# Two-layer block of RWKV, neighborhood and differential attention with modulated norms

A Trainium2 kernel in Tile, and a series of changes to it. Each change is traced through the code, then its result is given.

`run` goes through two layers over 512 token rows, 256 of which are output. `start` normalizes the rows, transposes them on TensorE, applies the modulation columns `A` and `B`, and splits each feature block into a high and a low float32r part that `mm3` multiplies in three products. The generators `rwkv` and `attn` are then woven with `fill`, which produces projections, gates and branch merges, before `outproj` and `residual` close the layer. SBUF and PSUM tiles come from tagged pools whose slots are granted in code order within a tag, and the tile framework places every semaphore. `keep_in_program_order` pins chosen instructions, such as the loads of `chunk` while `in_order` is set.

## The inputs

The reference program's inputs, by name, type and shape:

~~~text
x: float32 [1, 256, 1024]
c: float32 [1, 1024]
ctx: float32 [1, 256, 1024]
c_ctx: float32 [1024]
w_mod: float32 [2, 1024, 3072]
b_mod: float32 [2, 3072]
g_pre: float32 [2, 1024]
g_post: float32 [2, 1024]
w_in: float32 [2, 1024, 9472]
shift_mu: float32 [2, 2, 1792]
k_k: float32 [2, 512]
k_a: float32 [2, 512]
r_k: float32 [2, 8, 64]
w0: float32 [2, 2, 512]
w_up: float32 [2, 2, 64, 512]
a0: float32 [2, 2, 512]
a_up: float32 [2, 2, 64, 512]
ln_x_g: float32 [2, 512]
ln_x_b: float32 [2, 512]
rpb: float32 [2, 8, 15, 31]
lam_q: float32 [2, 2, 64]
lam_k: float32 [2, 2, 64]
diff_subln: float32 [2, 128]
w_branch: float32 [2, 3, 512, 1024]
w_out: float32 [2, 1024, 1024]
~~~

## The kernel

This version passes the check below. Parts that the changes do not touch are left out, as marked.

~~~python
import math
from contextlib import ExitStack
import numpy as np
import concourse.bass as bass
import concourse.tile as tile
from concourse import mybir
from concourse._compat import with_exitstack
F32 = mybir.dt.float32
F32R = mybir.dt.float32r
I32 = mybir.dt.int32
AF = mybir.ActivationFunctionType
ALU = mybir.AluOpType
AX = mybir.AxisListType
PSUM = bass.MemoryType.PSUM
DRAM = bass.MemoryType.DRAM
L = 2
NX = 256
T = 512
GN_EPS = 64e-5
SUBLN_EPS = 1e-5
RMS_EPS = 1e-6
NEG = -1e30
DECAY = math.exp(-0.5)
PCOL = {}
# ... lines 25 to 29 left out
NPC = _n
CCOL = {}
# ... lines 32 to 36 left out
NCC = _n
def _constants():
    p = np.arange(128)
    c = np.zeros((128, NCC), np.float32)
    def put(name, a):
        c[:, CCOL[name][0]:CCOL[name][1]] = a
# ... lines 43 to 62 left out
    cs = np.concatenate([np.tile(np.cos(ang), (2, 1)), np.tile(np.sin(ang), (2, 1))], 1)
    return c, cs
def _layout(x, c, ctx, c_ctx, w_mod, b_mod, g_pre, g_post, w_in, shift_mu, k_k, k_a, r_k,
            w0, w_up, a0, a_up, ln_x_g, ln_x_b, rpb, lam_q, lam_k, diff_subln, w_branch, w_out):
    A = np.asarray
    out = {}
    out["xt"] = np.concatenate([A(x)[0], A(ctx)[0]], 0)
    out["cv"] = np.stack([A(c)[0], A(c_ctx)], -1).reshape(8, 128, 2).transpose(1, 0, 2)
    def chunks(w, kc, nc_):
        l, r, cc = w.shape
        return w.reshape(l, r // (128 * kc), kc, 128, cc // nc_, nc_).transpose(0, 4, 1, 3, 2, 5)
# ... lines 74 to 81 left out
    def col(a):
        a = A(a).reshape(L, -1)
        return a.reshape(L, -1, 128).transpose(0, 2, 1)
# ... lines 85 to 90 left out
    b2 = np.broadcast_to(b2, (L, 2, 2, 32, 4, 128)).reshape(L, 128, 512)
    wide = lambda a: np.broadcast_to(a.reshape(L, 4, 1, 256), (L, 4, 32, 256)).reshape(L, 128, 256)
    out["rows"] = np.concatenate([b2, wide(bm[:, 2]), wide(A(g_post))], 2)
    out["lam"] = np.broadcast_to(
        np.concatenate([A(lam_q).reshape(L, 1, 128), A(lam_k).reshape(L, 1, 128)], 2), (L, 128, 256))
    twice = lambda w: np.concatenate([A(w).reshape(L, 2, 64, 2, 256).transpose(0, 3, 2, 1, 4)] * 2, 2)
    out["wup"], out["aup"] = twice(w_up), twice(a_up)
    ci = np.arange(64)
    cs = np.clip(ci - 8, 0, 48)
    ok = (ci[None] >= cs[:, None]) & (ci[None] < cs[:, None] + 16)
    ri = np.arange(4)
    dr = ri[None] - ri[:, None] + 7
    dc = np.clip(ci[None] - ci[:, None], -15, 15) + 15
    g = A(rpb)[:, :, dr[:, None, :, None], dc[None, :, None, :]]
    g = np.where(ok[None, None, None, :, None, :], g, np.float32(NEG))
    out["nb"] = g.reshape(L, 4, 2, 2, 128, 256).transpose(0, 3, 1, 4, 2, 5)
    out["cst"], out["cos"] = _constants()
    return {k: np.ascontiguousarray(v, dtype=np.float32) for k, v in out.items()}
NSLOT = 52
class K:
    def __init__(self, tc, io, out):
        self.tc, self.nc, self.io, self.out = tc, tc.nc, io, out
        self.n = 0
        self.have = {}
        self.in_order = False
        self.yl = [dict(inv=(59.8, 32.75), qq=(6, 9.66), step=(6, 6), na=(2.5, 1.19), diff=(0.8, 2.9),
                        A=(0, 0), B=(0, 4), G=(0, 0), C=(5.6, 7.2)),
                   dict(inv=(25.5, 54), qq=(6, 6.9), step=(6, 6), na=(0, 2.3), diff=(4.72, 8.12),
                        A=(0, 0), B=(0, 0), G=(0, 0), C=(8, 8))]
    def count(self):
        self.n += 1
        return self.n
    def slot(self, shape=(128, 512), dt=F32):
        self.n += 1
        return self.slab.tile(list(shape), dt, tag="k", name=f"k{self.n}")
    def small(self, w, dt=F32):
        self.n += 1
        return self.smp.tile([128, w], dt, tag=f"s{w}", bufs={1: 16, 8: 8}.get(w, 5), name=f"s{self.n}")
    def ps(self, tag, shape=(128, 512)):
        self.n += 1
        return self.psp.tile(list(shape), F32, tag=tag, bufs=self.psb.get(tag, 2), name=f"{tag}{self.n}")
    def act(self, out, in_, func=AF.Copy, **kw):
        return self.nc.scalar.activation(out=out, in_=in_, func=func, **kw)
    def dma(self, eng, out, in_):
        return eng.dma_start(out=out, in_=in_)
    def mset(self, eng, ap, v):
        return eng.memset(ap, v)
    def rcp(self, out, in_):
        return self.nc.vector.reciprocal(out=out, in_=in_)
    def cp(self, out, in_):
        return self.nc.vector.tensor_copy(out, in_)
    def red(self, out, in_, op, **kw):
        return self.nc.vector.tensor_reduce(out=out, in_=in_, axis=AX.X, op=op, **kw)
    def vtr(self, out, in_):
        return self.nc.vector.transpose(out=out, in_=in_)
    def tt(self, out, a, b, op, eng=None):
        return (eng or self.nc.vector).tensor_tensor(out=out, in0=a, in1=b, op=op)
    def ts(self, out, a, s1, s2=None, op0=ALU.mult, op1=None, eng=None):
        kw = dict(op1=op1) if op1 is not None else {}
        return (eng or self.nc.vector).tensor_scalar(out=out, in0=a, scalar1=s1, scalar2=s2, op0=op0, **kw)
    def stt(self, out, a, s, b, op0, op1):
        return self.nc.vector.scalar_tensor_tensor(out=out, in0=a, scalar=s, in1=b, op0=op0, op1=op1)
    def mm(self, out, lhsT, rhs, start=True, stop=True):
        return self.nc.tensor.matmul(out, lhsT=lhsT, rhs=rhs, start=start, stop=stop)
    def tr(self, out, in_):
        k = in_.shape[0]
        return self.nc.tensor.transpose(out, in_, self.ident[0:k, 0:k])
    def rsqrt(self, v, n, scale, eps, op=ALU.add, rows=128):
        a, b, y, t = (self.small(n) for _ in range(4))
        self.ts(a, v, scale, eps, ALU.mult, op)
        self.ts(y.bitcast(I32), a.bitcast(I32), -0.5, float(0x5F3759DF), ALU.mult, ALU.add)
        self.ts(b, a, -0.5 * 0.375 ** 3)
        self.tt(t, y, y, ALU.mult)
        self.tt(t, t, a, ALU.mult)
        self.stt(t, t, -10.0 / 3.0, t, ALU.add, ALU.mult)
        self.stt(y, t, 5.0, y, ALU.add, ALU.mult)
        self.tt(t, y, y, ALU.mult)
        self.tt(t, t, b, ALU.mult)
        self.stt(y, t, 1.5 * 0.375, y, ALU.add, ALU.mult)
        return y
    def chunk(self, ap, slab=False):
        self.n += 1
        w = self.slot() if slab else self.wr.tile([128, 512], F32, tag="wr", name=f"wr{self.n}")
        ins = self.dma(self.nc.sync, w, ap.rearrange("p a b -> p (a b)"))
        if self.in_order:
            self.tc.keep_in_program_order(ins)
        return w
    def split(self, ap):
        w = self.chunk(ap)
        h = self.wh.tile([128, 512], F32R, tag="wh", name=f"wh{self.n}")
        lo = self.wl.tile([128, 512], F32R, tag="wl", name=f"wl{self.n}")
        self.act(h, w)
        self.tt(lo, w, h.bitcast(F32), ALU.subtract)
        return (h.rearrange("p (a b) -> p a b", a=2), lo.rearrange("p (a b) -> p a b", a=2))
    def split_act(self, src, dhi, dlo, scale=None):
        if scale is None:
            self.act(dhi, src)
            self.tt(dlo, src, dhi.bitcast(F32), ALU.subtract)
        else:
            self.act(dhi, src, scale=scale)
            self.stt(dlo, src, scale, dhi.bitcast(F32), ALU.mult, ALU.subtract)
    def mm3(self, out, lh, rh, start, stop):
        self.mm(out, lh[0], rh[0], start, False)
        self.mm(out, lh[0], rh[1], False, False)
        self.mm(out, lh[1], rh[0], False, stop)
    def z_part(self, w, kh, p, j, c0, n):
        for k in range(2):
            kk = 2 * kh + k
            self.mm3(p[j], [a[:, k, 128 * j:128 * j + 128] for a in w],
                     [h[kk][:, c0:c0 + n] for h in self.h], kk == 0, kk == 7)
    def skewed(self, l, c, part, us):
        w = []
        for kh in range(4):
            w.append(self.split(self.io["wi"][l, c, kh]))
            part(w[kh], kh, 0)
            if kh:
# ... lines 207 to 209 left out
        part(w[3], 3, 1)
    def z_pair(self, l, c, c0, n):
        p = [self.ps("z", (128, n)) for _ in range(2)]
        yield from self.skewed(l, c, lambda w, kh, j: self.z_part(w, kh, p, j, c0, n), n * 0.0051)
        return p
    def z_tok(self, l, c, dst, off):
        p = [self.ps("z", (128, 2, 256)) for _ in range(2)]
        def part(w, kh, j):
            for t in range(2):
                for k in range(2):
                    kk = 2 * kh + k
                    c0 = 256 * j + 128 * t
                    self.mm3(p[j][:, t, :], [h[kk][:, c0:c0 + 128] for h in self.h],
                             [a[:, k, :] for a in w], kk == 0 and t == 0, kk == 7 and t == 1)
        yield from self.skewed(l, c, part, 2.6)
        for t in range(2):
            o = self.gs.tile([128, 2, 256], F32, tag="gs", name=f"gs{self.count()}_{t}")
            self.act(o, p[t])
            self.dma(self.nc.sync, dst[:, 2 * t:2 * t + 2, off:off + 256], o)
        yield 2.6
    def z_feat(self, l, c, n, dst, scale=1.0):
        p = yield from self.z_pair(l, c, 0, n)
        ts, store = self.stages(n)
        for j in range(2):
            self.act(ts[j], p[j], scale=scale)
        store(dst[:, :, :n])
        yield n * 0.0102
    def params(self, l):
        pc = self.par.tile([128, NPC], F32, tag="pc", bufs=2, name=f"pc{l}")
        self.dma(self.nc.gpsimd, pc, self.io["pc"][l])
        P = {k: pc[:, a:b] for k, (a, b) in PCOL.items()}
        P["dv"] = self.par.tile([128, 64], F32, tag="dv", bufs=2, name=f"dv{l}")
        return P
    def derived(self, l, P):
        d = P["dv"]
        late = self.tc.keep_in_program_order
        P["mu1"] = d[:, 0:14]
        late(self.tt(P["mu1"], P["mup"], P["mun"], ALU.add))
        late(self.ts(P["mu1"], P["mu1"], -1.0, 1.0, ALU.mult, ALU.add))
        P["kkh"] = d[:, 14:18]
        late(self.ts(P["kkh"], P["kk"], 0.5))
        P["ka2"] = d[:, 18:22]
        late(self.ts(P["ka2"], P["ka"], 0.5))
        P["ka1"] = d[:, 22:26]
        late(self.ts(P["ka1"], P["ka"], -0.5, 1.0, ALU.mult, ALU.add))
        P["a0h"] = d[:, 26:34]
        late(self.ts(P["a0h"], P["a0"], 0.5))
        P["w0h"] = d[:, 39:47]
        late(self.ts(P["w0h"], P["w0"], 0.5))
        li = 0.8 - 0.6 * math.exp(-0.3 * l)
        P["sub"] = d[:, 34:35]
        late(self.ts(P["sub"], P["subln"], 1.0 - li))
        lam = self.stage(256)
        self.dma(self.nc.gpsimd, lam, self.io["lam"][l])
        pr = lam[:, 0:128].rearrange("p (a b) -> p a b", a=2)
        late(self.tt(pr, pr, lam[:, 128:256].rearrange("p (a b) -> p a b", a=2), ALU.mult))
        e = d[:, 36:38]
        late(self.red(e, pr, ALU.add))
        self.act(e, e, AF.Exp)
        P["nlam"] = d[:, 38:39]
        late(self.tt(P["nlam"], d[:, 37:38], d[:, 36:37], ALU.subtract))
        late(self.ts(P["nlam"], P["nlam"], -li, None, ALU.add))
    def cvec(self):
        c = self.const.tile([128, 8, 2], F32, tag="cv", name="cv")
        th = self.const.tile([128, 8, 2], F32, tag="cvt", name="cvt")
        self.cs = self.const.tile([128, 8, 16, 2], F32, tag="cs", name="cs")
        self.dma(self.nc.sync, c, self.io["cv"])
        self.act(th, c, AF.Tanh, scale=0.5)
        self.stt(th, th, 1.0, c, ALU.add, ALU.mult)
        self.ts(self.cs, th.rearrange("p k (o s) -> p k o s", o=1).to_broadcast([128, 8, 16, 2]), 0.5)
    def mod_load(self, l, ws, n):
        for i in range(len(ws), min(n, 32)):
            ws.append(self.chunk(self.io["wm"][l, i // 8, i % 8], True))
    def mod_rows(self, l, P, ws):
        rows = self.slot()
        self.dma(self.nc.gpsimd, rows, self.io["rows"][l, :, 0:512])
        mp = self.ps("y", (128, 4, 128))
        A = self.par.tile([128, 2, 4, 2], F32, tag="mA", bufs=2, name=f"mA{l}")
        B = self.par.tile([128, 2, 4, 2], F32, tag="mB", bufs=2, name=f"mB{l}")
        gp = P["gpre"].rearrange("p (g q) -> p g q", q=2)
        P["A"], P["B"] = A.rearrange("p s g q -> p s (g q)"), B.rearrange("p s g q -> p s (g q)")
        for g in range(4):
            for k in range(8):
                for i in range(4):
                    ins = self.mm(mp[32 * i:32 * i + 32, g, :], self.cs[:, k].rearrange("p a b -> p (a b)"),
                                  ws[8 * g + k][:, 128 * i:128 * i + 128], k == 0, k == 7)
                    if l and g == k == i == 0:
                        self.tc.keep_in_program_order(ins)
                yield 0.3
            row = rows[:, 128 * g:128 * g + 128]
            self.tt(row, mp[:, g], row, ALU.add)
            tq = self.ps("z", (128, 2, 2, 32))
            self.tr(tq.rearrange("p a b c -> p (a b c)"), row)
            for s in range(2):
                self.stt(A[:, s, g], tq[:, 1, :, s], 1.0, gp[:, g], ALU.add, ALU.mult)
                self.act(B[:, s, g], tq[:, 0, :, s])
            self.have["mod", l, g] = True
            yield 0
    def mod_gate(self, l, P):
        mp = self.ps("y", (128, 256))
        for k in range(8):
            ws = [self.chunk(self.io["wg"][l, k, i]) for i in range(2)]
            for g in range(4):
                self.mm(mp[32 * g:32 * g + 32, :], self.cs[:, k].rearrange("p a b -> p (a b)"),
                        ws[g // 2][:, 256 * (g % 2):256 * (g % 2) + 256], k == 0, k == 7)
            yield 0.5
        row = self.stage(512)
        self.dma(self.nc.gpsimd, row, self.io["rows"][l, :, 512:1024])
        gt = self.par.tile([128, 256], F32, tag="gt", bufs=2, name=f"gt{l}")
        self.tt(gt, mp, row[:, 0:256], ALU.add)
        self.tt(gt, gt, row[:, 256:512], ALU.mult)
        for s in range(2):
            self.dma(self.nc.sync, self.td[l][:, s, :], gt[s:128:32, :])
    def gate_rows(self, l, s):
        G = [self.slot((128, 2, 256)) for _ in range(2)]
        for half in range(2):
            self.dma(self.nc.gpsimd, G[half],
                     self.td[l][2 * half:2 * half + 2, s, :].partition_broadcast(128))
        return [g.rearrange("p a b -> p (a b)") for g in G]
    def norm_rows(self, xs, inplace=False):
        ss = self.small(4)
        for t in range(2):
            for j in range(2):
                junk = self.stage(512)
                self.act(junk, xs[t][j], AF.Square, accum_out=ss[:, 2 * t + j:2 * t + j + 1])
        s2 = self.small(2)
        self.red(s2, ss.rearrange("p (t j) -> p t j", j=2), ALU.add)
        rs = self.rsqrt(s2, 2, 1.0 / 1024, RMS_EPS)
        hn = []
        for t in range(2):
            r = []
            for j in range(2):
                o = xs[t][j] if inplace else self.slot()
                if j == 0:
                    self.act(o, xs[t][j], AF.Copy, scale=rs[:, t:t + 1])
                else:
                    self.ts(o, xs[t][j], rs[:, t:t + 1])
                r.append(o)
            hn.append(r)
        return hn
    def turn_rows(self, hn, k, p):
        for t, h in enumerate(hn):
            ins = self.tr(p[:, 128 * t:128 * t + 128], h[k // 4][:, 128 * (k % 4):128 * (k % 4) + 128])
            if self.in_order and t == k == 0:
                self.tc.keep_in_program_order(ins)
    def h_new(self):
        self.h = ([self.slot(dt=F32R) for _ in range(8)], [self.slot(dt=F32R) for _ in range(8)])
    def start(self, l, P, xs, mod, ws, nr=T):
        self.in_order = l == 0
        self.mod_load(l, ws, 16)
        hn = self.norm_rows(xs[0:2], True) + self.norm_rows(xs[2:4], True)
        ht = []
        for _ in range(8 if l == 0 else 0):
            next(mod)
        for k in range(8):
            p = self.ps("b")
            self.turn_rows(hn, k, p)
            ht.append(self.slot())
            self.act(ht[k], p)
        self.h_new()
        chunks = (6, 2, 4)
        p = {}
        for g in range(5):
            while g < 4 and ("mod", l, g) not in self.have:
                next(mod, None)
            for i, c in enumerate(chunks if g else ()):
                if g == 1:
                    p[c] = [self.ps("zab"[i]) for _ in range(2)]
                w = self.split(self.io["wi"][l, c, g - 1])
                for j in range(2):
                    self.z_part(w, g - 1, p[c], j, 0, T)
            if g:
                self.mod_load(l, ws, 8 * g + 16)
            for k in (2 * g, 2 * g + 1) if g < 4 else ():
                for s in range(2):
                    c = slice(256 * s, 256 * s + 256)
                    self.ts(ht[k][:, c], ht[k][:, c], P["A"][:, s, k:k + 1], P["B"][:, s, k:k + 1], ALU.mult, ALU.add)
                self.split_act(ht[k], self.h[0][k], self.h[1][k])
        self.in_order = False
        self.now(mod)
        self.derived(l, P)
        self.rwkv_wa(l, P, p[6], 0, T)
        row = [self.rwkv_rows(l, P, 0, w, p[c], 0, T, True) for w, c in ((0, 2), (2, 4))]
        r = self.now(self.z_pair(l, 0, 0, nr))
        self.have["rx", l, 0] = True
        self.have["rz", l, 0] = row[0], self.rwkv_rows(l, P, 0, 1, r, 0, nr, nr == T) or [None, None], row[1]
    def stage(self, n):
        return self.gs.tile([128, n], F32, tag="gs", name=f"gs{self.count()}")
    def stages(self, n):
        if n <= 256:
            t = self.gs.tile([128, 2, n], F32, tag="gs", name=f"gs{self.count()}")
            return [t[:, 0, :], t[:, 1, :]], lambda dst: self.dma(self.nc.sync, dst, t)
        ts = [self.stage(n), self.stage(n)]
        def store(dst):
            for j in range(2):
                self.dma(self.nc.sync, dst[:, j, :], ts[j])
        return ts, store
    def pair_load(self, src, n, q=None):
        if n <= 256:
            t = self.slot((128, 2, n))
            self.dma(q or self.nc.gpsimd, t, src)
            return [t[:, 0, :], t[:, 1, :]]
        ts = [self.slot((128, n)) for _ in range(2)]
        for j in range(2):
            self.dma(q or self.nc.gpsimd, ts[j], src[:, j, :])
        return ts
    def shift(self, P, ps, j, n, o=None):
        if o is None:
            o = self.slot((128, n))
        self.act(o, ps, AF.Copy, scale=P["mu1"][:, j:j + 1])
        o3, p3 = (a.rearrange("p (s t) -> p s t", t=256) for a in (o, ps))
        self.stt(o3[:, :, 1:], p3[:, :, :-1], P["mup"][:, j:j + 1], o3[:, :, 1:], ALU.mult, ALU.add)
        self.stt(o3[:, :, :-1], p3[:, :, 1:], P["mun"][:, j:j + 1], o3[:, :, :-1], ALU.mult, ALU.add)
        return o
    def rwkv_wa(self, l, P, p, c0, n):
        wl, la = self.shift(P, p[0], 12, n), self.shift(P, p[1], 13, n)
        for s in range(c0 // 256, (c0 + n) // 256):
            c = slice(256 * s - c0, 256 * s - c0 + 256)
            t = self.slot((128, 256))
            self.act(t, wl[:, c], AF.Tanh)
            self.have["wa", l, s] = self.stacked(t), self.stacked(la[:, c])
    def stacked(self, x):
        o = self.slot((128, 2, 256), F32R)
        for d in range(2):
            h, w = slice(64 * d, 64 * d + 64), slice(64 - 64 * d, 128 - 64 * d)
            self.act(o[h, d], x[h])
            self.tt(o[w, d], x[h], o[h, d].bitcast(F32), ALU.subtract)
        return o
    def twin(self, ap):
        h, lo = self.slot((128, 2, 256), F32R), self.slot((128, 2, 256), F32R)
        w = self.wr.tile([128, 2, 256], F32, tag="wr", name=f"wr{self.count()}")
        self.dma(self.nc.gpsimd, w, ap)
        self.act(h, w)
        self.tt(lo, w, h.bitcast(F32), ALU.subtract, self.nc.gpsimd)
        return h, lo
    def lora(self, p, w, x, d, j):
        c = slice(128 * j, 128 * j + 128)
        self.mm(p, w[0][:, d, c], x[:, d], True, False)
        self.mm(p, w[1][:, d, c], x[:, d], False, True)
    def rwkv_rows(self, l, P, g, w, p, c0, n, keep=False):
        tile_ = lambda j: 2 * (2, 0, 4)[w] + 2 * g + j
        dst = self.rd[l][g][:, :, w, :]
        if not keep:
            ts, store = self.stages(n)
            for j in range(2):
                self.shift(P, p[j], tile_(j), n, ts[j])
            store(dst[:, :, c0:c0 + n])
            return None
        row = []
        for j in range(2):
            o = self.shift(P, p[j], tile_(j), n)
            if n > 256:
                self.dma(self.nc.gpsimd, dst[:, j, c0:c0 + n - 256], o[:, 0:n - 256])
            row.append(o[:, n - 256:n])
        return row
    def rwkv_z(self, l, P, g, c0, n, nr, keep=False):
        r = []
        for w, (c, m) in enumerate(((2 + g, n), (g, nr), (4 + g, n))):
# ... lines 468 to 477 left out
    def rwkv(self, l, P, last):
        nq = NX if last else T
        H = None
        for sg in range(2):
            H = yield from self.rwkv_seg(l, P, sg, sg == 1 or not last, H)
    def rwkv_seg(self, l, P, sg, wy, H):
# ... lines 484 to 487 left out
        e["PC"] = self.par.tile([128, 4, 8], F32, tag="PC", bufs=2, name=f"PC{self.n}")
        e["UV"] = [self.k4.tile([128, 2, 8, 64], F32, tag="k4", name=f"UV{self.n}_{n}") for n in range(4)]
        e["Lab"] = self.inv.tile([128, 32, 64], F32, tag="Lab", name=f"Lab{self.n}")
# ... lines 491 to 497 left out
        H, Y = yield from self.rwkv_steps(e, H)
# ... lines 499 to 565 left out
    def pair_scaled(self, e, i):
# ... lines 567 to 569 left out
        Pi = self.pi.tile([128, 2, 4, 65], F32, tag="pi", name=f"pi{self.n}")
# ... lines 571 to 582 left out
        AR = self.k4.tile([128, 2, 4, 128], F32, tag="k4", name=f"ar{self.n}")
        BK = self.k4.tile([128, 2, 4, 128], F32, tag="k4", name=f"bk{self.n}")
# ... lines 585 to 594 left out
    def pair_scores(self, e, i):
# ... lines 596 to 622 left out
        if wy:
            RS = self.slot((128, 2, 4, 64))
# ... lines 625 to 637 left out
    def rwkv_inv(self, e):
# ... lines 639 to 641 left out
        inv = lambda: self.inv.tile([128, 32, 32], F32, tag="X", bufs=3, name=f"X{self.count()}")
        X = inv()
# ... lines 644 to 653 left out
        for s in range(1, 31):
            m = 31 - s
            tmp = self.inv.tile([128, m, s], F32, tag="tmp", bufs=2, name=f"tmp{self.n}_{s}")
# ... lines 657 to 660 left out
        RA, RB = inv(), inv()
# ... lines 662 to 666 left out
        for hf in range(2):
            QQ = self.ps("a", (128, 16, 32))
            for k in range(16):
                for d in range(2):
                    rs, ra, cs = off(d)
                    N = RB if d == 0 else RA
# ... lines 673 to 677 left out
        for d in range(2):
            R = RA if d == 0 else RB
# ... lines 680 to 683 left out
        for hf in range(2):
            EE = self.ps("a", (128, 16, 32))
            for k in range(16):
                for d in range(2):
                    rs, ra, cs = off(d)
                    R = RA if d == 0 else RB
# ... lines 690 to 694 left out
    def rwkv_steps(self, e, H):
        wy, sg, Lab, UV, PC, S = e["wy"], e["sg"], e["Lab"], e["UV"], e["PC"], e["S"]
        half = lambda d: slice(64 * d, 64 * d + 64)
        Y = [self.slot((128, 8, 64)) for _ in range(2)] if wy else None
# ... lines 699 to 701 left out
        for n in range(4):
# ... lines 703 to 716 left out
            zs = self.k4.tile([128, 8, 64], F32, tag="k4", name=f"zs{self.n}_{n}")
# ... lines 718 to 725 left out
            if not (sg == 1 and n == 3):
# ... lines 727 to 730 left out
                Hn = self.st.tile([128, 8, 64], F32, tag="H", bufs=2, name=f"H{self.n}_{n}")
                pcb = PC[:, n].rearrange("p (h o) -> p h o", o=1).to_broadcast([128, 8, 64])
                src = hps
                if not first:
                    src = self.k4.tile([128, 8, 64], F32, tag="k4", name=f"ht{self.n}_{n}")
# ... lines 736 to 752 left out
            H = Hn
# ... lines 754 to 786 left out
    def rwkv_out(self, l, nq):
        return [o for g in range(2) for o in self.pair_load(self.od[l][g][:, :, :nq], nq)]
    def gate_load(self, l, b, g, c0, n, j=None):
        self.need("gate", l, 2 * b + g)
        shape = [128, 2, n] if j is None else [128, n]
        t = self.gl.tile(shape, F32, tag="gl", name=f"gl{self.count()}")
        src = self.gd[l][2 * b + g][:, :, c0:c0 + n]
        self.dma(self.nc.gpsimd, t, src if j is None else src[:, j, :])
        return t
    def gates(self, l, n, b):
        for g in range(2):
            p = yield from self.z_pair(l, (7, 15, 23)[b] + g, 0, n)
            ts, store = self.stages(n)
            for j in range(2):
                self.act(ts[j], p[j], AF.Tanh, scale=0.5)
                self.stt(ts[j], ts[j], 1.0, p[j], ALU.add, ALU.mult)
            store(self.gd[l][2 * b + g][:, :, :n])
            self.have["gate", l, 2 * b + g] = True
            yield n * 0.0102
# ... lines 806 to 814 left out
    def softmax(self, s, nk):
        m = self.small(1)
        self.red(m, s, ALU.max, negate=True)
        p, den = self.slot((128, nk)), self.small(1)
        self.act(p, s, AF.Exp, bias=m, accum_out=den)
        rd = self.small(1)
        self.rcp(rd, den)
        return p, rd, den
    def attn_z(self, l, w, nq):
        c = (9, 17)[w]
        for jj in range(2):
            yield from self.z_feat(l, c + jj, nq, self.qd[l][w][jj], 0.125)
            yield from self.z_feat(l, c + 2 + jj, T, self.kd[l][w][jj])
        for jj in range(2):
            yield from self.z_tok(l, c + 4 + jj, self.vd[l][w], 256 * jj)
        self.have["attn", l, w] = True
    def twice(self, src, n):
        t = self.k4.tile([128, 2, n], F32, tag="k4", name=f"tw{self.count()}")
        src = src.rearrange("(h p) t -> p h t", h=2)
        for m in range(2):
            self.dma(self.nc.sync, t[64 * m:64 * m + 64], src)
        return [t[:, 0, :], t[:, 1, :]]
    def qk_stack(self, i, q, k, nq, doubled):
# ... lines 838 to 856 left out
        def scores(out, c, k0):
            self.mm(out, a[:, c], b[:, k0:], True, False)
            self.mm(out, lo[:, c], b[:, k0:], False, True)
        return scores
    def pipe(self, units):
        n = max(len(u[0]) for u in units)
        for i in range(len(units) + n - 1):
            for s in range(n):
                if 0 <= i - s < len(units) and s < len(units[i - s][0]):
                    units[i - s][0][s]()
            yield units[min(i, len(units) - 1)][1]
    def attn(self, l, P, last):
        a = self.na(l, last)
        first, b = self.diff(l, P, last)
        n = len(a)
        for i, u in enumerate(first):
            f = a[n // 2 + 4 * i][0][0]
            a[n // 2 + 4 * i][0][0] = lambda f=f, u=u: (f(), u())
        yield from self.pipe(a + b)
    def na(self, l, last):
# ... lines 877 to 880 left out
        def pair(i):
            src = lambda d: d[l][0][i // 2][:, i % 2, :]
            q, k = self.twice(src(self.qd)[:, :nq], nq), self.twice(src(self.kd), T)
            s2.append([self.qk_stack(h, q[h], k[h], nq, True) for h in range(2)])
        pair(0)
        for g in range(2):
            t = self.k4.tile([128, 2, T], F32, tag="k4", name=f"at{self.count()}")
# ... lines 888 to 907 left out
        def turn(i, hp, qt):
            p = pr.pop((i, hp, qt))
            nt = 4 if qt < 2 else 2
            pt = self.ps("b", (128, nt, 128))
            for t in range(nt):
                self.tr(pt[:, t], p[:, 128 * t:128 * t + 128])
            for hf in range(nt // 2):
                key = i, hp, hf if qt < 2 else 2
                if qt % 2 == 0:
                    PT[key] = self.slot((128, 2, 256))
                self.act(PT[key][:, :, 128 * (qt % 2):128 * (qt % 2) + 128], pt[:, 2 * hf:2 * hf + 2])
# ... lines 919 to 939 left out
        return [([lambda f=f, u=u: f(*u) for f in (scores, turn, values)], self.yl[l]["na"][u[2] // 2])
                for u in units]
    def rope(self, x, cs):
        x = x[:, 0:256]
        rp = self.ps("b", (128, 256))
        self.mm(rp, self.rot, x)
        t = self.slot((128, 256))
        self.tt(t, rp, cs[:, 1, :], ALU.mult)
        self.tt(x, x, cs[:, 0, :], ALU.mult)
        self.tt(x, x, t, ALU.add)
    def diff(self, l, P, last):
# ... lines 951 to 955 left out
        og, gts = [None] * 4, {}
        def load(g):
            self.need("attn", l, 1)
            if g == 0:
                cs = self.slot((128, 2, 256))
                self.dma(nc.gpsimd, cs, self.io["cos"].rearrange("p (a b) -> p a b", a=2))
                cos.append(cs)
            q = self.pair_load(self.qd[l][1][g][:, :, :nq], nq, nc.sync)
            k = self.pair_load(self.kd[l][1][g], T, nc.sync)
            for j in range(2):
                raw[2 * g + j] = q[j], k[j]
            if g == 0:
                for t in range(2):
                    v.extend(self.pair_load(self.vd[l][1][:, 2 * t:2 * t + 2, :], T, nc.sync))
        def turned(h):
            q, k = raw.pop(h)
            self.rope(q, cos[0])
            self.rope(k, cos[0])
            sc[h] = [self.qk_stack(m, q, k, nq, False) for m in range(2)]
        keys = lambda qt: (4, 0) if qt < 2 else (2, 256)
        def scores(qt, h, m):
            nk, k0 = keys(qt)
            s = self.ps("a", (128, 128 * nk))
            sc[h][m](s, slice(128 * qt, 128 * qt + 128), k0)
            pm[qt, h, m] = self.softmax(s, 128 * nk)
        def combine(qt, h):
            (p0, _, d0), (p1, r1, _) = pm[qt, h, 0], pm[qt, h, 1]
            c = self.small(1)
            self.stt(c, r1, P["nlam"], d0, ALU.mult, ALU.mult)
            self.stt(p0, p1, c, p0, ALU.mult, ALU.add)
        def first(qt, h):
            scores(qt, h, 0)
            scores(qt, h, 1)
            combine(qt, h)
            if qt == 0 and h == 0:
                load(1)
            if qt == 1 and h < 3:
                turned(h + 1)
        def turn(qt, h):
            nk, k0 = keys(qt)
            p0 = pm[qt, h, 0][0]
            pt = self.ps("b", (128, nk, 128))
            for t in range(nk):
                self.tr(pt[:, t], p0[:, 128 * t:128 * t + 128])
            wt[qt, h] = self.slot((128, nk, 128))
            self.act(wt[qt, h], pt)
        def values(qt, h):
            nk, k0 = keys(qt)
            if qt == 0:
                op[h] = self.ps("y", (128, nqt, 128))
                O[h] = self.slot((128, nqt, 128))
            for t in range(nk):
                self.mm(op[h][:, qt, :], wt[qt, h][:, t], v[t + k0 // 128][:, 128 * h:128 * h + 128],
                        t == 0, t == nk - 1)
            self.act(O[h][:, qt], op[h][:, qt], scale=pm[qt, h, 0][1])
        def norm(g):
            ss = self.small(2 * nqt)
            for j in range(2):
                sq = self.slot((128, nqt, 128))
                self.act(sq, O[2 * g + j], AF.Square)
                self.red(ss[:, nqt * j:nqt * j + nqt], sq, ALU.add)
            gts[g] = [self.gate_load(l, 2, g, 256 * s, 256) for s in range(nqt // 2)]
            rs = self.rsqrt(ss, 2 * nqt, 1.0 / 128, SUBLN_EPS).rearrange("p (a b o) -> p a b o", a=2, o=1)
            for j in range(2):
                self.tt(O[2 * g + j], O[2 * g + j], rs[:, j].to_broadcast([128, nqt, 128]), ALU.mult)
        def close(g):
            for h in (2 * g, 2 * g + 1):
                og[h] = self.slot((128, nq))
                for s in range(nqt // 2):
                    p = self.ps("b", (128, 256))
                    for t in range(2):
                        self.tr(p[:, 128 * t:128 * t + 128], O[h][:, 2 * s + t])
                    self.stt(og[h][:, 256 * s:256 * s + 256], p, P["sub"], gts[g][s][:, h % 2], ALU.mult, ALU.mult)
            if g:
                self.have["og", l, 2] = og
        nop = lambda: None
        units = []
        for h in range(4):
            for qt in range(nqt):
                units.append(([lambda f=f, u=(qt, h): f(*u) for f in (first, turn, values)],
                              self.yl[l]["diff"][qt // 2]))
            if h % 2:
                units.append(([nop, nop, nop, lambda g=h // 2: norm(g), lambda g=h // 2: close(g)], 0))
        return (lambda: load(0), lambda: turned(0)), units
    def merge(self, l, b, acc, nq):
        while ("og", l, b) not in self.have:
            yield None
        og = []
        for o in self.have["og", l, b] if b else self.rwkv_out(l, nq):
            og.append((self.slot((128, nq), F32R), self.slot((128, nq), F32R)))
            self.split_act(o, *og[-1])
        ths = []
        for c in range(4):
            w = [self.split(self.io["wb"][l, b, c, kh]) for kh in range(2)]
            for a in range(len(ths), min(c + 2, 4)):
                self.need("mgate", l, 4 * b + a)
                ths.append(self.pair_load(self.md[l][4 * b + a][:, :, :nq], nq))
            for j in range(2):
                dt = 2 * c + j
                th = ths[c][j]
                p = self.ps("zab"[dt % 3] if b == 2 else "z", (128, nq))
                for k in range(4):
                    self.mm3(p, [a[:, k % 2, 128 * j:128 * j + 128] for a in w[k // 2]], og[k], k == 0, k == 3)
                if acc[dt] is None:
                    acc[dt] = self.slot((128, nq))
                    self.stt(acc[dt], th, 1.0, p, ALU.add, ALU.mult)
                else:
                    self.stt(th, th, 1.0, p, ALU.add, ALU.mult)
                    self.tt(acc[dt], acc[dt], th, ALU.add, self.nc.gpsimd)
            yield nq * 0.0102
    def merged(self, acc, nq):
        s = []
        for k in range(8):
            hl = (self.slot((128, nq), F32R), self.slot((128, nq), F32R))
            self.split_act(acc[k], *hl, scale=0.25)
            s.append(hl)
        return s
    def outproj(self, l, s, ns, ss, ahead):
        G = [self.gate_rows(l, st) for st in range(ns)]
        y = []
        for t in range(2 * ns):
            yt = self.k4.tile([128, 2, 512], F32, tag="k4", name=f"y{self.count()}")
            y.append([yt[:, 0, :], yt[:, 1, :]])
        for c in range(4):
            p = [self.ps("za"[c % 2], (128, 2, 256)) for _ in range(ns)]
            for kh in range(4):
                w = self.split(self.io["wo"][l, c, kh])
                ahead(4 * c + kh)
                for t in range(2 * ns):
                    for k in range(2):
                        kk = 2 * kh + k
                        self.mm3(p[t // 2][:, t % 2, :], [a[:, 128 * t:128 * t + 128] for a in s[kk]],
                                 [a[:, k, :] for a in w], kk == 0 and t % 2 == 0, kk == 7 and t % 2 == 1)
            cs = slice(256 * (c % 2), 256 * (c % 2) + 256)
            for t in range(2 * ns):
                pt = p[t // 2][:, t % 2, :]
                self.act(self.stage(256), pt, AF.Square, accum_out=ss[:, 4 * t + c:4 * t + c + 1])
                self.tt(y[t][c // 2][:, cs], pt, G[t // 2][c // 2][:, cs], ALU.mult)
        return y
    def rows_load(self, src, t, xs):
        xs.append([self.slot(), self.slot()])
        for j in range(2):
            self.dma(self.nc.sync, xs[t][j], src[128 * t:128 * t + 128, 512 * j:512 * j + 512])
    def residual(self, y, ss, xs, last):
        n = len(y)
        s2 = self.small(n)
        self.red(s2, ss.rearrange("p (t j) -> p t j", j=4), ALU.add)
        rs = self.rsqrt(s2, n, 1.0 / 1024, RMS_EPS)
        for t in range(n):
            for j in range(2):
                rows = slice(128 * t, 128 * t + 128)
                xo = xs[t][j]
                self.stt(xo, y[t][j], rs[:, t:t + 1], xo, ALU.mult, ALU.add)
                if last:
                    self.dma(self.nc.sync, self.out[rows, 512 * j:512 * j + 512], xo)
                elif t < 2:
                    self.dma(self.nc.gpsimd, self.xd[rows, 512 * j:512 * j + 512], xo)
    def run(self):
        tc, nc, io = self.tc, self.nc, self.io
        with ExitStack() as es:
            pool = lambda name, bufs, **kw: es.enter_context(tc.tile_pool(name=name, bufs=bufs, **kw))
# ... lines 1117 to 1129 left out
            dt_ = lambda n, shape: dr.tile(list(shape), F32, tag=n, name=n)
# ... lines 1131 to 1139 left out
            self.xd = dr.tile([NX, 1024], F32, tag="xd", name="xd")
            self.cvec()
            xs = []
            for t in range(4):
                o = self.k4.tile([128, 2, 512], F32, tag="k4", name=f"x{t}")
                self.dma(self.nc.sync, o, io["xt"][128 * t:128 * t + 128].rearrange("p (a b) -> p a b", a=2))
                xs.append([o[:, 0, :], o[:, 1, :]])
            cst = self.const.tile([128, NCC], F32, tag="cst", name="cst")
# ... lines 1148 to 1150 left out
            P = self.params(0)
            ws = []
            self.start(0, P, xs, self.mod_rows(0, P, ws), ws)
            for l in range(L):
# ... lines 1155 to 1157 left out
                PN = None if last else self.params(l + 1)
                def mods():
                    if l == 0:
                        yield from self.mod_gate(l, P)
                    if not last:
                        yield from self.mod_gate(l + 1, PN)
                def zs():
# ... lines 1165 to 1173 left out
                    yield from self.attn_z(l, 1, nq)
                    yield from self.gates(l, nq, 2)
                    yield from self.mgates(l, nq, 1)
                    yield from self.mgates(l, nq, 2)
                fill = self.chain(self.both(mods(), zs()), self.merge(l, 0, acc, nq), self.merge(l, 1, acc, nq))
                self.weave(self.rwkv(l, P, last), fill, False)
                self.weave(self.attn(l, P, last), fill)
                self.now(self.merge(l, 2, acc, nq))
                s = self.merged(acc, nq)
                xsrc = io["xt"] if l == 0 else self.xd
                ws, xs = [], []
                if not last:
                    mod = self.mod_rows(l + 1, PN, ws)
                def ahead(i):
                    if i % 4 == 3 and i // 4 < (2 if last else 4):
                        self.rows_load(xsrc, i // 4, xs)
                    if not last and i >= 4:
                        self.mod_load(l + 1, ws, i)
                ss = self.small(8 if last else 16)
                y = self.outproj(l, s, 1 if last else 2, ss, ahead)
                if not last:
                    next(mod)
                self.residual(y, ss, xs, last)
                if not last:
                    self.start(l + 1, PN, xs, mod, ws, NX)
                P = PN
    def chain(self, *gens):
        for g in gens:
            yield from g
    def both(self, *gens):
        gens = list(gens)
        while gens:
            for g in list(gens):
                try:
                    yield next(g)
                except StopIteration:
                    gens.remove(g)
    def now(self, gen):
        try:
            while True:
                next(gen)
        except StopIteration as e:
            return e.value
    def need(self, *key):
        while key not in self.have:
            if next(self.fill) is None:
                raise RuntimeError(f"nothing provides {key}")
        return self.have[key]
    def weave(self, main, fill, drain=True):
        self.fill = fill
        debt = 0.0
# ... lines 1225 to 1238 left out
def kernel(**inputs):
# ... lines 1240 to 1243 left out
    io = {k: nc.dram_tensor(f"in_{k}", v.shape, F32, kind="ExternalInput").ap() for k, v in arrays.items()}
    out = nc.dram_tensor("out_x", (NX, 1024), F32, kind="ExternalOutput").ap()
# ... lines 1246 to 1250 left out
~~~

## The check

Each version is built for the chip and then run in the instruction-level simulator with its race detector on. The run must end, and the outputs must be finite and agree with the reference within bounds. A version can fail by a data race (a PSUM bank conflict among them), a semaphore race, a deadlock, NaN or inf, wrong values, a read of memory that it has not written, or a refusal by the build. The simulator fills memory that was never written with NaN and refuses most reads of bytes that still belong to an earlier tile. Tile gives a tile its slot at its first write; tiles of one tag take their slots in the order in which the code first writes them, while other ready work may be reordered; a deadlock over slots is found when the kernel is built.

## Change 1, to the kernel above

~~~diff
--- before.py
+++ after.py
@@ -354,12 +354,41 @@
                 self.tc.keep_in_program_order(ins)
     def h_new(self):
         self.h = ([self.slot(dt=F32R) for _ in range(8)], [self.slot(dt=F32R) for _ in range(8)])
+    def stream_in(self, P, hn, s):
+        c = slice(256 * s, 256 * s + 256)
+        for k in range(8):
+            p = self.ps("b", (128, 256))
+            self.turn_rows(hn, k, p)
+            t = self.slot((128, 256))
+            A, B = P["A"][:, s, k:k + 1], P["B"][:, s, k:k + 1]
+            self.ts(t, p, A, B, ALU.mult, ALU.add)
+            self.act(self.h[0][k][:, c], p, AF.Identity, scale=A, bias=B)
+            self.tt(self.h[1][k][:, c], t, self.h[0][k][:, c].bitcast(F32), ALU.subtract)
+    def norm_row(self, x):
+        ss = self.small(2)
+        for j in range(2):
+            self.act(self.stage(512), x[j], AF.Square, accum_out=ss[:, j:j + 1])
+        s2 = self.small(1)
+        self.red(s2, ss, ALU.add)
+        rs = self.rsqrt(s2, 1, 1.0 / 1024, RMS_EPS)
+        self.act(x[0], x[0], AF.Copy, scale=rs)
+        self.ts(x[1], x[1], rs)
+    def start_next(self, l, P, nr):
+        self.lo_eng = self.nc.gpsimd
+        r = self.now(self.z_pair(l, 0, 0, nr))
+        self.rwkv_rows(l, P, 0, 1, r, 0, nr, False)
+        self.now(self.gates(l, nr, 0))
+        self.lo_eng = None
+        self.rwkv_wa(l, P, self.now(self.z_pair(l, 6, 0, T)), 0, T)
+        row = [self.rwkv_rows(l, P, 0, w, self.now(self.z_pair(l, c, 0, T)), 0, T, True) for w, c in ((0, 2), (2, 4))]
+        self.have["rx", l, 0] = True
+        self.have["rz", l, 0] = row[0], [None, None], row[1]
     def start(self, l, P, xs, mod, ws, nr=T):
-        self.in_order = l == 0
+        self.in_order = True
         self.mod_load(l, ws, 16)
         hn = self.norm_rows(xs[0:2], True) + self.norm_rows(xs[2:4], True)
         ht = []
-        for _ in range(8 if l == 0 else 0):
+        for _ in range(8):
             next(mod)
         for k in range(8):
             p = self.ps("b")
~~~

The change adds the uncalled methods `stream_in`, `norm_row` and `start_next`, and makes `start` set `in_order` and step `mod` eight times in both layers. Two things are to be checked: whether every second-layer load that `chunk` keeps in program order can get its slot without waiting on work ordered behind it, and whether the added `next(mod)` steps find their `ws` weights loaded and a free `z` tile.

`chunk` marks its load and `turn_rows` its first transpose with `keep_in_program_order`, so each added order runs from code above to code below. The earliest unissued instruction then waits only for a slot, and only if its tag has too many live tiles. In `split` the two readers of a `wr` tile follow its load directly. In the slab, at most 16 `ws`, 8 `xs` tiles and `rows` are live before the transposes. The added steps finish `ws[0]` to `ws[7]` before the 8 `ht` tiles begin, so at most 25 are live there, where the kernel above also keeps `ws[1]` to `ws[7]` through the transposes. Every ordered load gets its slot.

`ahead` has loaded 15 chunks and `self.mod_load(l, ws, 16)` adds one. `run` has already stepped `mod` once, through `k` 0, so eight more steps cover `k` 1 to 7 and the end of group 0, all within `ws[0]` to `ws[7]`. `tq` is then the only live `z` tile: `outproj` last reads its `z` pair at `c` 2, and `p[6]` starts at `g == 1`. Group 1 reads `ws[8]` to `ws[15]`, which are also present.

Verdict: it passes the check.

Result: the version passed the check.

## Change 2, to the kernel above

~~~diff
--- before.py
+++ after.py
@@ -284,27 +284,43 @@
         rows = self.slot()
         self.dma(self.nc.gpsimd, rows, self.io["rows"][l, :, 0:512])
         mp = self.ps("y", (128, 4, 128))
-        A = self.par.tile([128, 2, 4, 2], F32, tag="mA", bufs=2, name=f"mA{l}")
-        B = self.par.tile([128, 2, 4, 2], F32, tag="mB", bufs=2, name=f"mB{l}")
-        gp = P["gpre"].rearrange("p (g q) -> p g q", q=2)
-        P["A"], P["B"] = A.rearrange("p s g q -> p s (g q)"), B.rearrange("p s g q -> p s (g q)")
+        A, B, gp = self.mod_tiles(l, P)
         for g in range(4):
             for k in range(8):
                 for i in range(4):
-                    ins = self.mm(mp[32 * i:32 * i + 32, g, :], self.cs[:, k].rearrange("p a b -> p (a b)"),
+                    self.mm(mp[32 * i:32 * i + 32, g, :], self.cs[:, k].rearrange("p a b -> p (a b)"),
                                   ws[8 * g + k][:, 128 * i:128 * i + 128], k == 0, k == 7)
-                    if l and g == k == i == 0:
-                        self.tc.keep_in_program_order(ins)
                 yield 0.3
-            row = rows[:, 128 * g:128 * g + 128]
-            self.tt(row, mp[:, g], row, ALU.add)
-            tq = self.ps("z", (128, 2, 2, 32))
-            self.tr(tq.rearrange("p a b c -> p (a b c)"), row)
-            for s in range(2):
-                self.stt(A[:, s, g], tq[:, 1, :, s], 1.0, gp[:, g], ALU.add, ALU.mult)
-                self.act(B[:, s, g], tq[:, 0, :, s])
+            self.mod_cols(A, B, gp, mp[:, g], rows[:, 128 * g:128 * g + 128], g)
             self.have["mod", l, g] = True
             yield 0
+    def mod_next(self, l, P):
+        rows = self.stage(512)
+        self.dma(self.nc.gpsimd, rows, self.io["rows"][l, :, 0:512])
+        A, B, gp = self.mod_tiles(l, P)
+        for g in range(4):
+            mp = self.ps("z", (128, 128))
+            for k in range(8):
+                w = self.chunk(self.io["wm"][l, g, k])
+                for i in range(4):
+                    self.mm(mp[32 * i:32 * i + 32, :], self.cs[:, k].rearrange("p a b -> p (a b)"),
+                            w[:, 128 * i:128 * i + 128], k == 0, k == 7)
+            self.mod_cols(A, B, gp, mp, rows[:, 128 * g:128 * g + 128], g)
+            yield 3.2
+            for _ in range(3):
+                yield 0
+    def mod_tiles(self, l, P):
+        A = self.par.tile([128, 2, 4, 2], F32, tag="mA", bufs=2, name=f"mA{l}")
+        B = self.par.tile([128, 2, 4, 2], F32, tag="mB", bufs=2, name=f"mB{l}")
+        P["A"], P["B"] = A.rearrange("p s g q -> p s (g q)"), B.rearrange("p s g q -> p s (g q)")
+        return A, B, P["gpre"].rearrange("p (g q) -> p g q", q=2)
+    def mod_cols(self, A, B, gp, mp, row, g):
+        self.tt(row, mp, row, ALU.add)
+        tq = self.ps("z", (128, 2, 2, 32))
+        self.tr(tq.rearrange("p a b c -> p (a b c)"), row)
+        for s in range(2):
+            self.stt(A[:, s, g], tq[:, 1, :, s], 1.0, gp[:, g], ALU.add, ALU.mult)
+            self.act(B[:, s, g], tq[:, 0, :, s])
     def mod_gate(self, l, P):
         mp = self.ps("y", (128, 256))
         for k in range(8):
~~~

The change moves parts of `mod_rows` into `mod_tiles` and `mod_cols`, adds an uncalled `mod_next`, and drops `keep_in_program_order` from the second layer's first modulation matmul. Two things are to be checked: whether `mod_cols` gets the same `mp`, `row`, `A`, `B` and `gp` views per `g`, and whether that matmul, free to be scheduled earlier, can take its `y` tile without blocking other work.

`mod_tiles` creates `A` and `B` with the same shape, tags and `bufs=2`, stores the rearranged views in `P["A"]` and `P["B"]`, and returns `gp` from `P["gpre"]`. For `g` 0 to 3 the call passes `mp[:, g]` and `rows[:, 128 * g:128 * g + 128]`, the slices that the removed lines formed. `mod_cols` adds into `row`, transposes into `tq`, and writes `A[:, s, g]` and `B[:, s, g]` for both `s`, in the old order. Each group gets the same views.

The freed matmul is the first write of `mp`, 512 fp32 per partition in tag `y`. Tiles of a tag are first written in code order, so `mp` cannot overtake a `y` tile written above it, such as `op[h]` of `diff`. Only `y` tiles further down can wait for it, and `start` requests only `z`, `a` and `b` before its `g == 3` pass finishes `mp`. Dropping the mark removes a wait and adds none, and the matmul still waits for `ws[0]` and `self.cs` as its operands. No circle can form.

Verdict: it passes the check.

Result: the version passed the check.

## Change 3, to the kernel above

~~~diff
--- before.py
+++ after.py
@@ -113,9 +113,9 @@
         self.n = 0
         self.have = {}
         self.in_order = False
-        self.yl = [dict(inv=(59.8, 32.75), qq=(6, 9.66), step=(6, 6), na=(2.5, 1.19), diff=(0.8, 2.9),
+        self.yl = [dict(inv=(59.8, 32.75), qq=(6, 9.66), step=(6, 6), na=(2.5, 1.19), diff=(0.8, 2.9), nd=(2, 5),
                         A=(0, 0), B=(0, 4), G=(0, 0), C=(5.6, 7.2)),
-                   dict(inv=(25.5, 54), qq=(6, 6.9), step=(6, 6), na=(0, 2.3), diff=(4.72, 8.12),
+                   dict(inv=(25.5, 54), qq=(6, 6.9), step=(6, 6), na=(1.0, 2.3), diff=(3, 8.12), nd=(0, 2),
                         A=(0, 0), B=(0, 0), G=(0, 0), C=(8, 8))]
     def count(self):
         self.n += 1
@@ -175,8 +175,8 @@
         if self.in_order:
             self.tc.keep_in_program_order(ins)
         return w
-    def split(self, ap):
-        w = self.chunk(ap)
+    def split(self, ap, w=None):
+        w = self.chunk(ap) if w is None else w
         h = self.wh.tile([128, 512], F32R, tag="wh", name=f"wh{self.n}")
         lo = self.wl.tile([128, 512], F32R, tag="wl", name=f"wl{self.n}")
         self.act(h, w)
@@ -282,7 +282,10 @@
             ws.append(self.chunk(self.io["wm"][l, i // 8, i % 8], True))
     def mod_rows(self, l, P, ws):
         rows = self.slot()
-        self.dma(self.nc.gpsimd, rows, self.io["rows"][l, :, 0:512])
+        ins = self.dma(self.nc.sync, rows, self.io["rows"][l, :, 0:512])
+        if self.in_order:
+            self.tc.keep_in_program_order(ins)
+        yield 0
         mp = self.ps("y", (128, 4, 128))
         A = self.par.tile([128, 2, 4, 2], F32, tag="mA", bufs=2, name=f"mA{l}")
         B = self.par.tile([128, 2, 4, 2], F32, tag="mB", bufs=2, name=f"mB{l}")
@@ -352,39 +355,47 @@
             ins = self.tr(p[:, 128 * t:128 * t + 128], h[k // 4][:, 128 * (k % 4):128 * (k % 4) + 128])
             if self.in_order and t == k == 0:
                 self.tc.keep_in_program_order(ins)
+    def h_feat(self, P, hn, k):
+        p = self.ps("b")
+        self.turn_rows(hn, k, p)
+        t = self.slot()
+        for s in range(2):
+            c = slice(256 * s, 256 * s + 256)
+            A, B = P["A"][:, s, k:k + 1], P["B"][:, s, k:k + 1]
+            self.ts(t[:, c], p[:, c], A, B, ALU.mult, ALU.add)
+            self.act(self.h[0][k][:, c], p[:, c], AF.Identity, scale=A, bias=B)
+        self.tt(self.h[1][k], t, self.h[0][k].bitcast(F32), ALU.subtract)
     def h_new(self):
         self.h = ([self.slot(dt=F32R) for _ in range(8)], [self.slot(dt=F32R) for _ in range(8)])
     def start(self, l, P, xs, mod, ws, nr=T):
         self.in_order = l == 0
-        self.mod_load(l, ws, 16)
+        chunks = (6, 2, 4)
+        raw = {}
+        def load(g):
+            self.mod_load(l, ws, 8 * g + 8)
+            for c in chunks if l == 0 and g < 4 else ():
+                raw[c, g] = self.chunk(self.io["wi"][l, c, g])
+        if l == 0:
+            next(mod)
+        load(0)
+        load(1)
         hn = self.norm_rows(xs[0:2], True) + self.norm_rows(xs[2:4], True)
-        ht = []
-        for _ in range(8 if l == 0 else 0):
-            next(mod)
-        for k in range(8):
-            p = self.ps("b")
-            self.turn_rows(hn, k, p)
-            ht.append(self.slot())
-            self.act(ht[k], p)
         self.h_new()
-        chunks = (6, 2, 4)
         p = {}
         for g in range(5):
-            while g < 4 and ("mod", l, g) not in self.have:
-                next(mod, None)
+            if g < 4:
+                while ("mod", l, g) not in self.have:
+                    next(mod, None)
+                for k in (2 * g, 2 * g + 1):
+                    self.h_feat(P, hn, k)
             for i, c in enumerate(chunks if g else ()):
                 if g == 1:
                     p[c] = [self.ps("zab"[i]) for _ in range(2)]
-                w = self.split(self.io["wi"][l, c, g - 1])
+                w = self.split(self.io["wi"][l, c, g - 1], raw.get((c, g - 1)))
                 for j in range(2):
                     self.z_part(w, g - 1, p[c], j, 0, T)
             if g:
-                self.mod_load(l, ws, 8 * g + 16)
-            for k in (2 * g, 2 * g + 1) if g < 4 else ():
-                for s in range(2):
-                    c = slice(256 * s, 256 * s + 256)
-                    self.ts(ht[k][:, c], ht[k][:, c], P["A"][:, s, k:k + 1], P["B"][:, s, k:k + 1], ALU.mult, ALU.add)
-                self.split_act(ht[k], self.h[0][k], self.h[1][k])
+                load(g + 1)
         self.in_order = False
         self.now(mod)
         self.derived(l, P)
@@ -1035,7 +1046,7 @@
                 units.append(([lambda f=f, u=(qt, h): f(*u) for f in (first, turn, values)],
                               self.yl[l]["diff"][qt // 2]))
             if h % 2:
-                units.append(([nop, nop, nop, lambda g=h // 2: norm(g), lambda g=h // 2: close(g)], 0))
+                units.append(([nop, nop, nop, lambda g=h // 2: norm(g), lambda g=h // 2: close(g)], self.yl[l]["nd"][h // 2]))
         return (lambda: load(0), lambda: turned(0)), units
     def merge(self, l, b, acc, nq):
         while ("og", l, b) not in self.have:
@@ -1193,6 +1204,7 @@
                 y = self.outproj(l, s, 1 if last else 2, ss, ahead)
                 if not last:
                     next(mod)
+                    next(mod)
                 self.residual(y, ss, xs, last)
                 if not last:
                     self.start(l + 1, PN, xs, mod, ws, NX)
~~~

The change replaces `ht` with a per-group `h_feat`, loads first-layer `wi` chunks ahead into `raw`, moves the `rows` load to the sync queue, and alters `yl` amounts. Two things are to be checked: whether the ordered `raw` loads can get `wr` slots before `split` frees earlier ones, and whether `h_feat` can get `b` tiles from `g == 2` on while `p[4]` accumulates in that tag.

`load(0)` and `load(1)` issue six `raw` loads of tag `wr` before the first `split`; `load(2)` and `load(3)` each add three after `split` has read three. Six are live at most. The slot count of `wr` is not printed, and the second place decides without it.

PSUM has 8 banks per partition, as the Trainium skill's page "PSUM — Partial Sum Buffer" states. The kernel above already keeps two `z` tiles of `p[6]` beside `tq`, two `a`, two `b`, and `mp` in `y` live together, one bank each, so `b` has exactly 2 slots. At `g == 1` `z_part` writes `p[4]` and takes both. They stay held until `rwkv_rows` reads them below the loop.

At `g == 2` `h_feat` with `k` 4 needs a third `b` tile for its transposes. That tile waits for the release of `p[4]`. The release waits for `z_part` to reach `kk == 7`, and its `kk` 4 step reads `self.h[0][4]`. `h_feat` writes that block only from the waiting tile, so the circle is closed.

Verdict: it deadlocks.

Result: the version deadlocked.

~~~text
DeadlockException: Deadlock detected!
Tile pi219_1195 (needed by I-1197, InstMemset from kernel.py::137) is waiting for a slot of tag 'pi' of pool 'pi' (bufs=1); all of that tag's slots are held by pi188_1041.
Tile b113_546 (needed by I-547, InstMatmult from kernel.py::157) is waiting for a slot of tag 'b' of pool 'psp' (bufs=2); all of that tag's slots are held by b91_467, b92_468.
If the tiles on a line above must be live at the same time, raise bufs= for their tag or give some of them another tag.
  line 1258, in kernel: with tile.TileContext(nc) as tc:
~~~

## Change 4, to the kernel above

This one passes the check and is taken as given; later changes start from it.

~~~diff
--- before.py
+++ after.py
@@ -113,9 +113,9 @@
         self.n = 0
         self.have = {}
         self.in_order = False
-        self.yl = [dict(inv=(59.8, 32.75), qq=(6, 9.66), step=(6, 6), na=(2.5, 1.19), diff=(0.8, 2.9),
+        self.yl = [dict(inv=(59.8, 32.75), qq=(6, 9.66), step=(6, 6), na=(2.5, 1.19), diff=(0.8, 2.9), nd=(2, 5),
                         A=(0, 0), B=(0, 4), G=(0, 0), C=(5.6, 7.2)),
-                   dict(inv=(25.5, 54), qq=(6, 6.9), step=(6, 6), na=(0, 2.3), diff=(4.72, 8.12),
+                   dict(inv=(25.5, 54), qq=(6, 6.9), step=(6, 6), na=(1.0, 2.3), diff=(3, 8.12), nd=(0, 2),
                         A=(0, 0), B=(0, 0), G=(0, 0), C=(8, 8))]
     def count(self):
         self.n += 1
@@ -175,8 +175,8 @@
         if self.in_order:
             self.tc.keep_in_program_order(ins)
         return w
-    def split(self, ap):
-        w = self.chunk(ap)
+    def split(self, ap, w=None):
+        w = self.chunk(ap) if w is None else w
         h = self.wh.tile([128, 512], F32R, tag="wh", name=f"wh{self.n}")
         lo = self.wl.tile([128, 512], F32R, tag="wl", name=f"wl{self.n}")
         self.act(h, w)
@@ -282,7 +282,10 @@
             ws.append(self.chunk(self.io["wm"][l, i // 8, i % 8], True))
     def mod_rows(self, l, P, ws):
         rows = self.slot()
-        self.dma(self.nc.gpsimd, rows, self.io["rows"][l, :, 0:512])
+        ins = self.dma(self.nc.sync, rows, self.io["rows"][l, :, 0:512])
+        if self.in_order:
+            self.tc.keep_in_program_order(ins)
+        yield 0
         mp = self.ps("y", (128, 4, 128))
         A = self.par.tile([128, 2, 4, 2], F32, tag="mA", bufs=2, name=f"mA{l}")
         B = self.par.tile([128, 2, 4, 2], F32, tag="mB", bufs=2, name=f"mB{l}")
@@ -352,44 +355,53 @@
             ins = self.tr(p[:, 128 * t:128 * t + 128], h[k // 4][:, 128 * (k % 4):128 * (k % 4) + 128])
             if self.in_order and t == k == 0:
                 self.tc.keep_in_program_order(ins)
+    def h_feat(self, P, hn, k):
+        p = self.ps("b")
+        self.turn_rows(hn, k, p)
+        t = self.slot()
+        for s in range(2):
+            c = slice(256 * s, 256 * s + 256)
+            A, B = P["A"][:, s, k:k + 1], P["B"][:, s, k:k + 1]
+            self.ts(t[:, c], p[:, c], A, B, ALU.mult, ALU.add)
+            self.act(self.h[0][k][:, c], p[:, c], AF.Identity, scale=A, bias=B)
+        self.tt(self.h[1][k], t, self.h[0][k].bitcast(F32), ALU.subtract)
     def h_new(self):
         self.h = ([self.slot(dt=F32R) for _ in range(8)], [self.slot(dt=F32R) for _ in range(8)])
     def start(self, l, P, xs, mod, ws, nr=T):
         self.in_order = l == 0
-        self.mod_load(l, ws, 16)
+        chunks = (6, 2)
+        raw = {}
+        def load(g):
+            self.mod_load(l, ws, 8 * g + 8)
+            for c in chunks if l == 0 and g < 4 else ():
+                raw[c, g] = self.chunk(self.io["wi"][l, c, g])
+        if l == 0:
+            next(mod)
+        load(0)
+        load(1)
         hn = self.norm_rows(xs[0:2], True) + self.norm_rows(xs[2:4], True)
-        ht = []
-        for _ in range(8 if l == 0 else 0):
-            next(mod)
-        for k in range(8):
-            p = self.ps("b")
-            self.turn_rows(hn, k, p)
-            ht.append(self.slot())
-            self.act(ht[k], p)
         self.h_new()
-        chunks = (6, 2, 4)
         p = {}
         for g in range(5):
-            while g < 4 and ("mod", l, g) not in self.have:
-                next(mod, None)
+            if g < 4:
+                while ("mod", l, g) not in self.have:
+                    next(mod, None)
+                for k in (2 * g, 2 * g + 1):
+                    self.h_feat(P, hn, k)
             for i, c in enumerate(chunks if g else ()):
                 if g == 1:
                     p[c] = [self.ps("zab"[i]) for _ in range(2)]
-                w = self.split(self.io["wi"][l, c, g - 1])
+                w = self.split(self.io["wi"][l, c, g - 1], raw.get((c, g - 1)))
                 for j in range(2):
                     self.z_part(w, g - 1, p[c], j, 0, T)
             if g:
-                self.mod_load(l, ws, 8 * g + 16)
-            for k in (2 * g, 2 * g + 1) if g < 4 else ():
-                for s in range(2):
-                    c = slice(256 * s, 256 * s + 256)
-                    self.ts(ht[k][:, c], ht[k][:, c], P["A"][:, s, k:k + 1], P["B"][:, s, k:k + 1], ALU.mult, ALU.add)
-                self.split_act(ht[k], self.h[0][k], self.h[1][k])
+                load(g + 1)
         self.in_order = False
         self.now(mod)
         self.derived(l, P)
         self.rwkv_wa(l, P, p[6], 0, T)
-        row = [self.rwkv_rows(l, P, 0, w, p[c], 0, T, True) for w, c in ((0, 2), (2, 4))]
+        row = [self.rwkv_rows(l, P, 0, w, p[c], 0, T, True) for w, c in ((0, 2),)]
+        row.append(self.rwkv_rows(l, P, 0, 2, self.now(self.z_pair(l, 4, 0, T)), 0, T, True))
         r = self.now(self.z_pair(l, 0, 0, nr))
         self.have["rx", l, 0] = True
         self.have["rz", l, 0] = row[0], self.rwkv_rows(l, P, 0, 1, r, 0, nr, nr == T) or [None, None], row[1]
@@ -1035,7 +1047,7 @@
                 units.append(([lambda f=f, u=(qt, h): f(*u) for f in (first, turn, values)],
                               self.yl[l]["diff"][qt // 2]))
             if h % 2:
-                units.append(([nop, nop, nop, lambda g=h // 2: norm(g), lambda g=h // 2: close(g)], 0))
+                units.append(([nop, nop, nop, lambda g=h // 2: norm(g), lambda g=h // 2: close(g)], self.yl[l]["nd"][h // 2]))
         return (lambda: load(0), lambda: turned(0)), units
     def merge(self, l, b, acc, nq):
         while ("og", l, b) not in self.have:
@@ -1193,6 +1205,7 @@
                 y = self.outproj(l, s, 1 if last else 2, ss, ahead)
                 if not last:
                     next(mod)
+                    next(mod)
                 self.residual(y, ss, xs, last)
                 if not last:
                     self.start(l + 1, PN, xs, mod, ws, NX)
~~~

## Change 5, on top of change 4

~~~diff
--- before.py
+++ after.py
@@ -369,7 +369,7 @@
         self.h = ([self.slot(dt=F32R) for _ in range(8)], [self.slot(dt=F32R) for _ in range(8)])
     def start(self, l, P, xs, mod, ws, nr=T):
         self.in_order = l == 0
-        chunks = (6, 2)
+        chunks = (6, 2, 4)
         raw = {}
         def load(g):
             self.mod_load(l, ws, 8 * g + 8)
~~~

The change adds chunk 4 to `chunks` in `start`, so it is loaded ahead into `raw` and accumulated in `p[4]`, while the later `z_pair` for chunk 4 remains. Two things are to be checked: whether `h_feat` can get `b` tiles from `g == 2` on while `p[4]` accumulates in that tag, and whether the additional ordered `raw` loads can get `wr` slots.

`"zab"[i]` gives the third entry of `chunks` the tag `b`, so at `g == 1` `p[4]` becomes two `b` tiles and `z_part` writes both. Their last access is the `kk == 7` matmul at `g == 4`. The Trainium skill's page "PSUM — Partial Sum Buffer" gives 8 banks per partition. In the version it starts from, `p[6]` with `tq` needs three `z` tiles, `p[2]` two `a` tiles and `mp` one `y` tile, a bank each, which leaves `b` at most 2 slots.

At `g == 2` `h_feat` for `k` 4 asks for another `b` tile, and 0 of 2 are free. First writes within a tag follow code order, so it cannot go ahead of `p[4]`. `p[4]` is released only after `kk` 4 to 7 have accumulated; `kk` 4 reads `self.h[0][4]`, which `h_feat` writes from the tile that is waiting. Neither side can move.

`load(0)` and `load(1)` now take six `wr` tiles before the first `split`, where four were taken. The count of that pool is not printed, and the circle in `b` closes without it.

Verdict: it deadlocks.

Result: the version deadlocked.

~~~text
DeadlockException: Deadlock detected!
Tile pi225_1269 (needed by I-1271, InstMemset from kernel.py::137) is waiting for a slot of tag 'pi' of pool 'pi' (bufs=1); all of that tag's slots are held by pi194_1115.
Tile b113_546 (needed by I-547, InstMatmult from kernel.py::157) is waiting for a slot of tag 'b' of pool 'psp' (bufs=2); all of that tag's slots are held by b91_467, b92_468.
If the tiles on a line above must be live at the same time, raise bufs= for their tag or give some of them another tag.
  line 1259, in kernel: with tile.TileContext(nc) as tc:
~~~
